# A change to a kernel

A Trainium2 kernel in raw Bass. Each change is traced through the code before it is run; then its result is given, and at the end why.

## The inputs

From the reference program:

~~~python
D_MODEL = 1024
BATCH = 1
SEQ = 512
DEPTH = 2
N_MEM = 256
EPS = 1e-6
HEAD_DIM = 128
RET_HEADS = D_MODEL // (2 * HEAD_DIM)
RET_DK = HEAD_DIM
RET_DV = HEAD_DIM
RET_CHUNK = 128
ROPE_BASE = 10000.0
HG_HEADS = D_MODEL // (2 * HEAD_DIM)
HG_DK = HEAD_DIM
HG_DV = HEAD_DIM
HG_CHUNK = 64
F_FLOOR = 1e-6
DSA_HEADS = D_MODEL // HEAD_DIM
DSA_HD = HEAD_DIM
DSA_BRANCHES = ((128, 1), (512, 4), (2048, 16))
DSA_BLOCK = 128
REL_BUCKETS = 32
REL_MAX_DIST = 2048
XA_HEADS = 4
XA_HD = D_MODEL // XA_HEADS
D_FF = ((8 * D_MODEL // 3 + 127) // 128) * 128
CONV_W = 3
N_EVEN = (DEPTH + 1) // 2
N_ODD = DEPTH // 2
EV_SIZES = (RET_HEADS * RET_DK, RET_HEADS * RET_DK, RET_HEADS * RET_DV, RET_HEADS * RET_DV,
            HG_HEADS * HG_DK, HG_HEADS * HG_DK, HG_HEADS * HG_DV, HG_HEADS * HG_DV)
EV_IN = sum(EV_SIZES)
EV_OUT = RET_HEADS * RET_DV + HG_HEADS * HG_DV
OD_IN = 3 * DSA_HEADS * DSA_HD
OD_OUT = DSA_HEADS * DSA_HD
CTX_LEN = 256
GRID_W = 64
A_GROUPS = 4
def setup_inputs(seed=0):
    out = dict(first_inputs(seed))
    for name, value in second_inputs(seed + 1).items():
        if name != "x":
            out[name + "_2"] = value
    return out
def setup_inputs(seed=0):
    import zlib
    import numpy as np
    out = dict(_drawn_inputs(seed))
    spreads = {}
    factors = {'ev_ret_norm_g': 4.965,
     'ev_hg_norm_g': 4.69,
     'od_q_norm_g': 8.0,
     'od_k_norm_g': 8.0,
     'xa_norm_g': 8.0,
     'xa_mem_norm_g': 8.0,
     'xa_q_norm_g': 8.0,
     'xa_k_norm_g': 8.0,
     'ffn_conv_b': 6.347,
     'norm_mix_w_2': 3.115,
     'norm_ffn_w_2': 3.083,
     'ab_sgu_norm_w_2': 8.0,
     'ab_sgu_b_2': 8.0,
     'ab_rel_bias_2': 8.0,
     'cd_decay_w_fwd_2': 4.219,
     'cd_decay_b_fwd_2': 22.373,
     'cd_decay_w_bwd_2': 3.999,
     'cd_decay_b_bwd_2': 22.876,
     'cd_head_norm_w_2': 8.0}
    for name, (base, spread) in spreads.items():
        noise = np.random.default_rng([zlib.crc32(name.encode()), seed]).standard_normal(out[name].shape)
        drawn = base * np.exp(spread * noise) if base else spread * noise
        out[name] = jnp.asarray(drawn.astype(out[name].dtype))
    for name, factor in factors.items():
        out[name] = (out[name] * factor).astype(out[name].dtype)
    return out
~~~

## The kernel

This version passes the check below. Parts that the changes do not touch are left out, as marked.

~~~python
from contextlib import ExitStack
import numpy as np
import concourse.bass as bass
from concourse import mybir
F32 = mybir.dt.float32
F32R = mybir.dt.float32r
I32 = mybir.dt.int32
ALU = mybir.AluOpType
ACT = mybir.ActivationFunctionType
AX = mybir.AxisListType
P = 128
D = 1024
KD = D // P
SEQ = 512
SIDE = 256
TX = SEQ // P
TS = SIDE // P
TALL = TX + TS
ALL = SEQ + SIDE
# ... lines 20 to 30 left out
GRID_W = 64
N_BUCKETS = 32
WIN = 14
HEADS8 = 8
CHUNK = 64
def shape_constants():
# ... lines 37 to 42 left out
    rot = np.zeros((P, P), f)
# ... lines 44 to 63 left out
    mult = ((delta >= 0) & (delta <= 128)).astype(int) + ((delta >= 0) & (delta % 4 == 0)) + (
        (delta >= 0) & (delta % 16 == 0))
# ... lines 66 to 80 left out
    rot = np.zeros((P, P), f)
# ... lines 82 to 111 left out
        self.nc, self.ins, self.out = nc, ins, out
# ... lines 113 to 149 left out
        self.ps = ctx.enter_context(nc.psum_tensor("ps", [P, 8, BANK], F32))
# ... lines 151 to 156 left out
        self.signals, self.latest, self.entry, self.lane = {}, {"main": {}, "lane": {}}, {}, None
# ... lines 158 to 210 left out
        before = self.whole[-1] if self.whole else None
# ... lines 212 to 215 left out
        elif before in self.sevens:
# ... lines 217 to 311 left out
        if (kk, part) in self.h_ready:
# ... lines 313 to 325 left out
    def share(self, e, x):
        if self.lane:
            a, b = self.lane.span
            self.lane.to(e, a + x * (b - a))
# ... lines 330 to 337 left out
        self.k, self.engine, self.key, self.lane, self.total, self.base, self.held, self._handle = k, engine, key, lane, 0, 0, 0, None
# ... lines 339 to 345 left out
    def up(self, by):
        self.total += by
        if self.engine != "dma":
            self.k.latest[self.lane][self.engine] = (self.handle, self.total)
        return self.handle, by
def stage_sems(k, stage, *names, counts=None):
    lane = "main" if counts is None else "lane"
    lanes = ["main"] if k.lane else ["main", "lane"]
    k.entry = {}
    for x in lanes:
        for e, mark in k.latest[x].items():
            k.entry.setdefault(e, []).append(mark)
    k.loads, k.begun = [x for x in k.loads if len(x[1]) < 4] + k.begun, []
    out = []
    for name in names:
        engine, what = name.split(":")
        key = f"{stage}_{what}" if engine == "dma" else f"{engine}_{what}"
        if lane == "lane":
            key += "_2"
        if key not in k.signals:
            k.signals[key] = Signal(k, engine, key, lane)
        x = k.signals[key]
        x.base = x.held if counts else x.total
        if counts:
            assert what in counts, what
            x.held += counts[what]
            x = Window(x)
        out.append(x)
    return out
# ... lines 375 to 379 left out
    def up(self, by):
        return self.shared.up(by)
# ... lines 382 to 385 left out
        self.span = (0.0, 0.0)
        self.steps = None
        k.lane = self
# ... lines 389 to 393 left out
        for start, last, body, done in self.bodies[e]:
# ... lines 395 to 419 left out
        self.k.lane = None
class Chain:
    def __init__(self, eng, sem):
        self.eng, self.sem, self.n = eng, sem, 0
    def __call__(self, ins):
        self.n += 1
        ins.then_inc(*self.sem.up(1))
        self.eng.wait_ge(*self.sem(self.n))
# ... lines 428 to 431 left out
def weight_plan(k):
    I, first = k.ins, {}
# ... lines 434 to 436 left out
    tiles = lambda w: w.rearrange("(k p) n -> p k n", p=P)
# ... lines 438 to 454 left out
    def mix(w, names):
        for name, c0, c1, rows in names:
            begin(name)
            by_rows(w, KD, c0, c1) if rows else by_columns(w, c0, c1)
# ... lines 459 to 472 left out
        gate, up = I["ffn_w_in"][l][:, 0:D_FF], I["ffn_w_in"][l][:, D_FF:2 * D_FF]
# ... lines 474 to 502 left out
def pipeline(k, name, n, mm, evac, end, banks=tuple(range(8)), owner=None):
    owner = owner or (lambda g: "dve" if g % 2 == 0 else "act")
    nb = len(banks)
    before = lambda g, who: sum(owner(x) == who for x in range(g))
    s_mm_done, s_dve_freed, s_act_freed, s_dve_chain, s_act_chain = stage_sems(k, name, "pe:mm_done", "dve:dve_freed", "act:act_freed", "dve:dve_chain", "act:act_chain")
    block = k.block
    bank = lambda g: k.ps[:, banks[g % nb], :]
# ... lines 510 to 524 left out
        link = Chain(dve, s_dve_chain)
# ... lines 526 to 532 left out
        link = Chain(act, s_act_chain)
# ... lines 534 to 551 left out
    bank = lambda g: k.ps[:, g % nx, :] if g < KD else k.ps[:, 4 + (g - KD) // 2, (g % 2) * SIDE:(g % 2 + 1) * SIDE]
# ... lines 553 to 619 left out
        for g, (kk, part) in enumerate(groups):
# ... lines 621 to 686 left out
    before = lambda g, who: sum(owner(x) == who for x in range(g))
# ... lines 688 to 793 left out
def project_rows(k, name, first, ncols, kt, tiles, evac, evac_on="both", y=None, loads=(), square=False, flow=True,
# ... lines 795 to 802 left out
    before = lambda g, who: sum(owner(x) == who for x in range(g))
# ... lines 804 to 812 left out
    if not lane:
        s_y_hi, s_y_lo, s_chain, s_sq = stage_sems(k, name, "act:y_hi", "dve:y_lo", "dve:chain", "act:sq")
# ... lines 815 to 820 left out
    bank = lambda g: k.ps[:, banks[g % nb], :]
# ... lines 822 to 855 left out
    def take_out(who, eng, i, link=None):
# ... lines 857 to 887 left out
        link = None if lane else Chain(dve, s_chain)
# ... lines 889 to 907 left out
def project_token(k, name, first, ncols, dst, tiles, act_fn=None, loads=(), scaled=None, **where):
# ... lines 909 to 914 left out
def twin_norms(k, lane, heads, gates, sq, factors, gates_ready):
    n = 4
    s_mean, s_centered, s_sq, s_sums, s_rr, s_chain, s_gated, s_done, s_y_hi, s_y_lo = stage_sems(
        k, "ev_norms", "pe:mean", "dve:centered", "act:sq", "pe:sums", "act:rr", "dve:dve_chain", "act:gated", "dve:done",
        "act:y_hi", "dve:y_lo")
    (hq, rq), gain = heads, ("hg_g", "ret_g")
# ... lines 921 to 971 left out
    def _(dve):
        k.join(dve, "pe", "dve", "act", "pool")
        link = Chain(dve, s_chain)
# ... lines 975 to 978 left out
        def weigh(which):
            dve.wait_ge(*s_rr(3 + which))
            for h in range(n):
                x = heads[which][:, h]
                link(dve.scalar_tensor_tensor(x, x, k.col(gain[which], h), factors[which][:, h], ALU.mult, ALU.mult))
# ... lines 984 to 1012 left out
def add_rows(k, gate):
    def evac(who, dve, c, t, bank, link):
        xs = k.X[:, t, c * BANK:(c + 1) * BANK]
        if gate:
            g, bufs = gate(t, c)
# ... lines 1018 to 1024 left out
def out_project(k, name, first, y, kt, gate=None, loads=(), early=(), flow=False, tiles=tuple(range(TX)),
# ... lines 1026 to 1030 left out
    span = slice(tiles[0] * P, (tiles[-1] + 1) * P)
    starts = starts or range(0, kt, KQ)
    size = lambda q: min(KQ, kt - starts[q])
    s_used, s_added, s_y_hi, s_y_lo, s_chain, s_sq = stage_sems(
# ... lines 1035 to 1052 left out
    bank = lambda c, t: k.ps[:, bank_of(c, t), :]
# ... lines 1054 to 1170 left out
        link = Chain(dve, s_chain)
# ... lines 1172 to 1228 left out
        self.bank, self.value, self.xn = bank, value, xn
        self.ts = TX if part == "x" else TS
        self.w = self.ts * P
        self.span = slice(0, SEQ) if part == "x" else slice(SEQ, ALL)
# ... lines 1233 to 1275 left out
    def __init__(self, k, name, l, which, added, rows, banks, values=None):
# ... lines 1277 to 1284 left out
        self.banks = banks
# ... lines 1286 to 1342 left out
def out_both(k, name, first, side_first, y, kt, gate, loads, l, which, early=(), values=None, fetched=None, ahead=None):
# ... lines 1344 to 1350 left out
    s_used, s_added, s_y_hi, s_y_lo, s_side_hi, s_side_lo, s_side_used, s_side_added, s_chain = stage_sems(
# ... lines 1352 to 1447 left out
    def _(act):
# ... lines 1449 to 1462 left out
        for q in range(nk):
            if q >= len(early):
# ... lines 1465 to 1468 left out
                act.copy(main_hi(q), main_rows(q)).then_inc(*s_y_hi.up(1))
# ... lines 1470 to 1494 left out
        link = Chain(dve, s_chain)
# ... lines 1496 to 1552 left out
        self.k, self.after, self.banks, self.seen = k, after, banks, []
# ... lines 1554 to 1565 left out
        ins = pe.matmul(k.ps[:, self.banks[0], :], k.ones[:], k.sum_of_squares, start=True, stop=True)
# ... lines 1567 to 1594 left out
        self.after, self.banks, self.seen = after, banks, []
# ... lines 1596 to 1598 left out
        for kk in range(KD):
# ... lines 1600 to 1687 left out
def out_columns(k, name, first, quarters, home, gain, loads=(), flow=True):
# ... lines 1689 to 1691 left out
    s_used, s_added, s_y_hi, s_y_lo = stage_sems(k, name, "pe:used", "dve:dve_freed", "act:y_hi", "dve:y_lo")
# ... lines 1693 to 1697 left out
    done = lambda m: s_used(n - 1 + m)
# ... lines 1699 to 1731 left out
    def _(act):
        k.join(act, "pe", "dve", "act", "pool")
        for q in range(nk):
            if q in fresh:
# ... lines 1736 to 1738 left out
                act.copy(k.slots[:, at[0]:at[0] + len(at), 0, :], src).then_inc(*s_y_hi.up(1))
# ... lines 1740 to 1775 left out
    bank = lambda h: k.ps[:, base + h % 4, 0:w]
# ... lines 1777 to 1848 left out
        link = Chain(dve, s_dve_chain)
# ... lines 1850 to 1887 left out
def attention(k, name, units, nk, scores, table, v_of, width, out_of, bufs, end=0):
# ... lines 1889 to 1897 left out
    s_scores, s_logits, s_negmax, s_exp, s_recip, s_transposed, s_pt, s_pv, s_out = stage_sems(k, name, "pe:scores", "dve:logits", "dve:negmax", "act:exp", "dve:recip", "pe:transposed", "act:pt", "pe:pv", "dve:out")
# ... lines 1899 to 1904 left out
    def _(pe):
        k.join(pe, "pe", "dve", "act", "pool")
        def do_scores(u):
# ... lines 1908 to 1910 left out
            scores(pe, h, it, [sbank(u, 0), sbank(u, 1)]).then_inc(*s_scores.up(1))
# ... lines 1912 to 1920 left out
        def do_pv(u):
            h, it = units[u]
            pe.wait_ge(*s_pt(ev[u]))
            if u >= 2:
                pe.wait_ge(*s_out(u - 1))
# ... lines 1926 to 1928 left out
            ins.then_inc(*s_pv.up(1))
# ... lines 1930 to 1937 left out
    def _(dve):
# ... lines 1939 to 1960 left out
        def take_out(u):
            h, it = units[u]
            r = sm(2, u)
            dve.wait_ge(*s_pv(u + 1))
            dve.reciprocal(r, sm(1, u)).then_inc(*s_recip.up(1))
            dve.wait_ge(*s_recip(u + 1))
            dve.tensor_scalar(out_of(h, it), k.ps[:, 6 + u % 2, 0:width], r, None, ALU.mult).then_inc(*s_out.up(1))
# ... lines 1968 to 1973 left out
    def _(act):
        def copy_pt(u):
            h, it = units[u]
            act.wait_ge(*s_transposed(u + 1))
            if u >= 2:
                act.wait_ge(*s_pv(u - 1))
# ... lines 1980 to 1996 left out
def attention_across(k, name, units, nk, scores, table, v_of, chunks, bufs, first, ready, values, homes):
# ... lines 1998 to 2001 left out
    s_scores, s_logits, s_negmax, s_exp, s_recip, s_diag, s_turned, s_pt, s_pv, s_hi, s_lo = stage_sems(
# ... lines 2003 to 2017 left out
    def _(pe):
# ... lines 2019 to 2028 left out
        def mix(u):
            h, it = units[u]
            pe.wait_ge(*s_pt(u + 1))
            for mark in values if u == 0 else ():
                pe.wait_ge(*mark)
            for c in range(chunks):
                if it == 0 and h < sets:
                    k.wait_bank(pe, obank(h, c))
            if it == 0 and h >= sets:
                pe.wait_ge(*s_lo(chunks * (h - sets + 1)))
            for c in range(chunks):
                for kt in range(nb(u)):
                    ins = pe.matmul(k.ps[:, obank(h, c), it * P:(it + 1) * P], v_of(h, kt, c), PT[:, u % 2, kt, :],
                                    start=kt == 0, stop=kt == nb(u) - 1)
            ins.then_inc(*s_pv.up(1))
        def score(u):
            if u >= len(score_banks):
                pe.wait_ge(*read(u - len(score_banks) + 1))
            else:
                k.wait_bank(pe, score_banks[u])
            if u % TX == 0:
                pe.wait_ge(*ready[units[u][0]])
            scores(pe, *units[u], sbank(u)).then_inc(*s_scores.up(1))
# ... lines 2052 to 2061 left out
    def _(dve):
        def largest(u):
# ... lines 2064 to 2066 left out
            if table:
# ... lines 2068 to 2070 left out
                dve.tensor_tensor(src, sbank(u), table(h, it), ALU.add).then_inc(*s_logits.up(1))
# ... lines 2072 to 2096 left out
    def _(act):
        def copy_pt(u):
            act.wait_ge(*s_turned(u + 1))
            if u >= 2:
                act.wait_ge(*s_pv(u - 1))
            act.copy(PT[:, u % 2, 0:nb(u), :].rearrange("p a b -> p (a b)"), tbank(u)).then_inc(*s_pt.up(1))
        def high(h):
            act.wait_ge(*s_pv(TX * h + TX))
            for c in range(chunks):
                act.copy(k.slots[:, homes[chunks * h + c], 0, :], k.ps[:, obank(h, c), :]).then_inc(*s_hi.up(1))
        for u in range(n + 4):
            if u < n:
# ... lines 2109 to 2113 left out
                src = L[:, u % 2, 0:nk(units[u][1])] if table else sbank(u)
# ... lines 2115 to 2131 left out
def attention_pairs(k, name, units, wide, scores, table, v_of, out_of, bufs, end=0, ahead=None):
    L, Pb, PT, diag, recips = bufs
# ... lines 2134 to 2139 left out
    s_scores, s_side, s_logits, s_negmax, s_exp, s_recip, s_diag, s_turned, s_pt, s_ptd, s_pv, s_recips, s_out = stage_sems(
        k, name, "pe:scores", "act:side", "dve:logits", "dve:negmax", "act:exp", "dve:recip", "dve:diag", "pe:transposed",
        "act:pt", "dve:pt_dve", "pe:pv", "act:recips", "dve:out")
    s_ahead_hi, s_ahead_lo = stage_sems(k, name, "act:ahead_hi", "dve:ahead_lo") if ahead else (None, None)
    block = k.block
    both = lambda x, m: x.rearrange("p (h n) -> p h n", h=2)[:, :, 0:m]
# ... lines 2146 to 2154 left out
    def _(pe):
        k.join(pe, "pe", "dve", "act", "pool")
        def score(u):
            if wide:
                for j in range(2):
                    if u:
                        pe.wait_ge(*s_logits(2 * u + j - 1))
                    scores(pe, *units[u], j, main(u, j), 0, SEQ).then_inc(*s_scores.up(1))
                if u:
                    pe.wait_ge(*s_side(u))
            elif u >= 2:
                pe.wait_ge(*s_exp(2 * (u - 1)))
            for j in range(2):
                ins = scores(pe, *units[u], j, xbanks(u)[:, j], SEQ, ALL)
            ins.then_inc(*s_scores.up(1))
# ... lines 2170 to 2177 left out
        def mix(u):
            p, it = units[u]
            pe.wait_ge(*s_pt((turns - 1 if wide else 1) * (u + 1)))
            if wide:
                pe.wait_ge(*s_ptd(u + 1))
            pe.wait_ge(*s_diag(u + 1))
            if it == 0 and p:
                pe.wait_ge(*s_out(p))
            a = it * P
            for kt in range(nb):
                for j in range(2):
                    pe.matmul(k.ps[64 * j:64 * j + 64, 6, a:a + P], v_of(2 * p + j, kt), PT[:, u % 2, j * nb + kt, :],
                              start=kt == 0, stop=kt == nb - 1)
            for j in range(2):
                ins = pe.matmul(k.ps[64 * j:64 * j + 64, 7, a:a + P], k.ones[:, 0:64], diag[:, u % 3, j, :], start=True,
                                stop=True)
            ins.then_inc(*s_pv.up(1))
        for u in range(n + 3):
            if u < n:
                score(u)
            if 2 <= u <= n + 1:
                turn_tiles(u - 2)
            if u >= 3:
                mix(u - 3)
    @block.vector
    def _(dve):
        def largest(u):
            p, it = units[u]
            if wide:
                if u >= 2:
                    dve.wait_ge(*s_exp(2 * (u - 1)))
                for j in range(2):
                    dve.wait_ge(*s_scores(3 * u + j + 1))
                    dve.tensor_tensor(both(L[:, u % 2], SEQ)[:, j], main(u, j), table(p, it)[:, j], ALU.add).then_inc(*s_logits.up(1))
# ... lines 2212 to 2218 left out
        def weights(u):
# ... lines 2220 to 2222 left out
            if u >= 3:
                dve.wait_ge(*s_pv(u - 2))
            dve.tensor_tensor(diag[:, u % 3], ap(k.ident, 0, [[0, 2], [1, P]]), ap(sm(2, u), 0, [[1, 2], [0, P]]),
                              ALU.mult).then_inc(*s_diag.up(1))
        def copy_pt(u):
            dve.wait_ge(*s_turned(turns * (u + 1)))
            if u >= 2:
                dve.wait_ge(*s_pv(u - 1))
            dve.tensor_copy(PT[:, u % 2, 8:12].rearrange("p a b -> p (a b)"), tbank(u, 2)).then_inc(*s_ptd.up(1))
        def take_out(p):
            dve.wait_ge(*s_recips(p + 1))
            dve.tensor_tensor(out_of(p), k.ps[:, 6, 0:per * P], recips[:, p % 2, 0:per * P],
                              ALU.mult).then_inc(*s_out.up(1))
# ... lines 2236 to 2249 left out
    def _(act):
        def copy_pt(u, g):
            if u >= 2 and g == 0:
                act.wait_ge(*s_pv(u - 1))
            act.wait_ge(*s_turned(turns * u + g + 1))
            act.copy(PT[:, u % 2, 4 * g:4 * g + 4].rearrange("p a b -> p (a b)"), tbank(u, g)).then_inc(*s_pt.up(1))
# ... lines 2256 to 2265 left out
        def sums(p):
            act.wait_ge(*s_pv(per * (p + 1)))
            if p >= 2:
                act.wait_ge(*s_out(p - 1))
            act.copy(recips[:, p % 2, 0:per * P], k.ps[:, 7, 0:per * P]).then_inc(*s_recips.up(1))
        for u in range(n + 4):
            if u >= 4 and (u - 3) % per == 0:
                sums((u - 3) // per - 1)
            if wide and u < n:
# ... lines 2275 to 2277 left out
                act.copy(both(L[:, u % 2], ALL)[:, :, SEQ:ALL], xbanks(u)).then_inc(*s_side.up(1))
# ... lines 2279 to 2284 left out
            if ahead and 1 <= u < 1 + KQ:
                act.copy(ahead[1][:, u - 1], ahead[0][:, u - 1]).then_inc(*s_ahead_hi.up(1))
    if ahead:
        k.bank_free, k.h_ready = {6: s_out(n // per), 7: s_recips(n // per)}, {}
# ... lines 2289 to 2293 left out
def turn(k, name, O, nf, tiles, dst, end=0):
# ... lines 2295 to 2314 left out
def setup(k):
    I = k.ins
# ... lines 2317 to 2338 left out
    def _(act):
# ... lines 2340 to 2342 left out
        act.copy(w_hi[:, low], raw[:, low]).then_inc(k.split_hi, 1)
        act.wait_ge(*s_cols(16))
        for i in range(4):
# ... lines 2346 to 2348 left out
            if i == 0:
                k.wait_landed(act, 0)
                act.copy(w_hi[:, high], raw[:, high]).then_inc(k.split_hi, 1)
# ... lines 2352 to 2394 left out
    def _(sp):
        sp.wait_ge(*s_copied(1))
        sp.dma_start(k.scratch, row).then_inc(*s_stored.up(16))
        k.loading(s_stored(16))
    for b in range(2):
        k.bank_free[b] = s_copied(1)
def rotary(k, name, tiles, table, bufs, banks=tuple(range(8))):
    cos, sin, rot = table[:, 0:SEQ], table[:, SEQ:2 * SEQ], table[:, 2 * SEQ:2 * SEQ + P]
    def mm(pe, g, bank):
        return pe.matmul(bank, rot, tiles[g], start=True, stop=True)
    def evac(who, dve, g, bank, link):
        x, b = tiles[g], bufs[:, g % 2, :]
        link(dve.tensor_tensor(b, bank, sin, ALU.mult))
# ... lines 2408 to 2429 stand in the diff
                pe.wait_ge(*s_out(h - 1))
            for j in range(TX):
                pe.wait_ge(*s_decayed(4 * h + j + 1))
# ... lines 2433 to 2465 stand in the diff
    masks, start = consts
    work, states, kdT, sc, last = bufs
    n_heads, nc = 4, SEQ // CHUNK
    halves = (8, 16, 32)
    s_sums, s_ages, s_weighed, s_state, s_marked, s_chain = stage_sems(
        k, "hg", "dve:hg_sums", "dve:hg_ages", "dve:hg_weighed", "dve:core_state", "dve:hg_marked", "dve:core_chain")
    s_exp, s_turned_out, s_out, s_scored, s_turned, s_kv, s_mixed, s_cleared = stage_sems(
        k, "hg", "act:hg_exp", "act:core_turned_out", "act:core_out", "pe:core_scored", "pe:core_turned", "pe:core_kv",
        "pe:core_mixed", "pool:hg_cleared")
    block = k.block
    kv_at = lambda c: k.ps[:, 3 + c % 2, c // 2 * P:(c // 2 + 1) * P]
    half = lambda x, n, which: x.rearrange("p (b two n) -> p b two n", two=2, n=n)[:, :, which]
    blocks = lambda x: x.rearrange("p (j t) -> p j t", j=TX)
    @block.gpsimd
    def _(pool):
        k.join(pool, "pe", "dve", "act", "pool")
        pool.memset(sc[0], 0.0)
        pool.memset(sc[1], 0.0).then_inc(*s_cleared.up(1))
    @block.tensor
    def _(pe):
        k.share("pe", 0.1)
        k.join(pe, "pe", "dve", "act", "pool")
        def score(h):
            a = work[h % 2]
            for lv in range(4):
                k.share("pe", 0.2 * h + 0.2 + 0.02 * lv if h else 0.0)
                pe.wait_ge(*s_weighed(6 * h + (2, 3, 4, 5)[lv]))
                if h or lv >= 2:
                    pe.wait_ge(*s_marked(4 * h + lv - 1))
                left, right = (a[:, 1], a[:, 0]) if lv == 0 else (a[:, 1 + lv], a[:, 1 + lv])
                for j in range(TX):
                    c = slice(j * P, (j + 1) * P)
                    ins = pe.matmul(k.ps[:, lv % 2, c], left[:, c], right[:, c], start=True, stop=True)
                ins.then_inc(*s_scored.up(1))
# ... lines 2500 to 2516 left out
        def mix(h):
            pe.wait_ge(*s_marked(4 * h + 4))
            pe.wait_ge(*s_state(h + 1))
            pe.wait_ge(*s_weighed(6 * h + 6))
            if h:
                pe.wait_ge(*s_out(h))
            for j in range(TX):
                c = slice(j * P, (j + 1) * P)
                pe.matmul(k.ps[:, 5, c], v[:, j, h * P:(h + 1) * P], sc[h % 2][:, c], start=True, stop=False)
                for c in range(max(1, 2 * j), 2 * j + 2):
                    t = slice(c * CHUNK, (c + 1) * CHUNK)
                    ins = pe.matmul(k.ps[:, 5, t], states[:, h % 2, c], work[h % 2][:, 6, t], start=False,
                                    stop=c % 2 == 1)
            ins.then_inc(*s_mixed.up(1))
        k.share("pe", 0.238)
        turn_keys(0)
        score(0)
# ... lines 2534 to 2536 left out
        for h in range(n_heads):
# ... lines 2538 to 2541 left out
            mix(h)
            if h + 1 < n_heads:
                chunk_states(h + 1)
                score(h + 1)
        k.share("pe", 1)
    @block.scalar
    def _(act):
        k.join(act, "pe", "dve", "act", "pool")
        def grow(h):
# ... lines 2551 to 2560 left out
            for x, n in enumerate(halves):
# ... lines 2562 to 2564 left out
        def turn_out(h):
# ... lines 2566 to 2568 left out
            act.copy(kdT[:, h % 2].rearrange("p a b -> p (a b)"), k.ps[:, 2, :]).then_inc(*s_turned_out.up(1))
# ... lines 2570 to 2576 left out
        for h in range(n_heads):
# ... lines 2578 to 2585 left out
            act.copy(y[:, h, :], k.ps[:, 5, :]).then_inc(*s_out.up(1))
        k.share("act", 1)
    @block.vector
    def _(dve):
        k.join(dve, "pe", "dve", "act", "pool")
        link = Chain(dve, s_chain)
        def ages(h):
# ... lines 2593 to 2602 left out
            for i, n in enumerate(halves):
# ... lines 2604 to 2609 left out
        def weigh(h):
            a = work[h % 2]
            dve.wait_ge(*s_exp(8 * h + 5))
            dve.tensor_tensor(a[:, 1], a[:, 1], key[:, h], ALU.mult)
            dve.tensor_tensor(a[:, 0], a[:, 0], q[:, h], ALU.mult).then_inc(*s_weighed.up(1))
            for x, n in enumerate(halves):
                dve.wait_ge(*s_exp(8 * h + 6 + x))
                t = a[:, 2 + x]
                dve.tensor_tensor(half(t, n, 0), half(t, n, 0), half(key[:, h], n, 0), ALU.mult)
                dve.tensor_tensor(half(t, n, 1), half(t, n, 1), half(q[:, h], n, 1), ALU.mult).then_inc(*s_weighed.up(1))
            dve.tensor_tensor(a[:, 6], a[:, 6], q[:, h], ALU.mult).then_inc(*s_weighed.up(1))
        def mark(h):
# ... lines 2622 to 2625 left out
            for lv in range(4):
                k.share("dve", 0.2 + 0.2 * h + 0.02 * lv)
                dve.wait_ge(*s_scored(4 * h + lv + 1))
                dve.copy_predicated(blocks(sc[h % 2]), ap(masks[:, lv], 0, [[0, TX], [1, P]]),
# ... lines 2630 to 2646 left out
        weigh(0)
        for h in range(n_heads):
# ... lines 2649 to 2654 left out
            if h + 1 < n_heads:
                weigh(h + 1)
# ... lines 2657 to 2659 left out
def hgrn_gates(k, f, key):
# ... lines 2661 to 2663 left out
    s_exp, s_sig, s_ln, s_mx, s_f, s_chain = stage_sems(k, "hg_f", "act:exp", "act:sig", "act:ln", "dve:mx", "dve:f",
# ... lines 2665 to 2679 left out
    def _(dve):
        k.join(dve, "pe", "dve", "act", "pool")
        link = Chain(dve, s_chain)
# ... lines 2683 to 2709 left out
def even_mixer(k, W):
    scales = Scales(k, "ev_scale", 1, (6, 7))
    rows = (lambda a, b: k.scale[:, a:b], scales)
    A, S = Arena(k), Arena(k, k.region(8, 4))
    side = k.X[:, TX:TALL, :].rearrange("p t d -> p (t d)")
    n, six, two = 4, (0, 1, 2, 3, 4, 5), (6, 7)
    hq, f, key, hv = A(n, SEQ), A(n, SEQ), A(n, SEQ), A(TX, 512)
    rq, rk, rv = A(n, SEQ), A(n, SEQ), A(TX, 512)
# ... lines 2718 to 2720 left out
    kdT, sc = A(2, TX, P), [S(SEQ), A(SEQ)]
    states = side.rearrange("p (a b c) -> p a b c", a=2, b=8)
    A.at = at
    decay, rope, tmp = A(n, SEQ), A(2 * SEQ + P), A(2, SEQ)
    scs = [side[:, 0:10 * P], A(10 * P)]
    hg, rg = key, f
    project_feature(k, "hg_qf", W["hg_qf"], 1024, lambda m, a, b: (hq if m < 4 else f)[:, m % 4, a:b], (0, SEQ),
                    banks=six, rows=rows, asides=[scales])
    early_loads(k, "hg", [(masks.rearrange("p a b -> p (a b)"), k.ins["hg_pairs"]), (start, k.ins["hg_start"])])
    lane = Lane(k)
# ... lines 2731 to 2733 left out
    project_token(k, "ret_v", W["ret_v"], 1, lambda i, t: rv[:, t, :], range(TX), lane=lane, banks=(4, 5, 6, 7),
                  scaled=scales)
    project_feature(k, "ret_qk", W["ret_qk"], 1024, lambda m, a, b: (rq if m < 4 else rk)[:, m % 4, a:b], (0, SEQ),
                    lane=lane, banks=two, rows=rows)
    hg_ready = project_feature(k, "hg_g", W["hg_g"], 512, lambda m, a, b: hg[:, m, a:b], (0, SEQ), lane=lane, banks=two,
                               hold=lambda: over["recurrence"], rows=rows)
    rg_ready = project_feature(k, "ret_g", W["ret_g"], 512, lambda m, a, b: rg[:, m, a:b], (0, SEQ), lane=lane,
                               banks=(6, 7, 4, 5), rows=rows)
    lane.all_to(0.5)
    hgrn_gates(k, f, key)
    lane.all_to(5)
    lane.span = (5.5, 16)
    last = k.stat[:, 40:56].rearrange("p (a b) -> p a b", a=2)
    hgrn_core(k, hq, key, f, hv, hq, (masks, start), (work, states, kdT, sc, last))
# ... lines 2748 to 2757 stand in the diff
                lambda m: k.col("xa_g0", m), loads=[(k.MT[:], k.ins["memT"].rearrange("(k p) n -> p k n", p=P))])
def memory_attention(k, W, l):
    side = k.side_home = (4, 8)[l]
    A = Arena(k)
    q, mk, mv = A(KD, SEQ), A(KD, SIDE), A(TS, D)
    Pb, PT, sq, diag = A(3, SIDE), A(2, TS, P), A(4, SEQ), A(2, P)
    rr, rr2 = A(4, SEQ), A(4, SIDE)
    side_squares, side_sum, side_scale = A(2, SIDE), A(SIDE), A(SIDE)
    row = A(640 + HEADS8 + 640)
    if l == 0:
        picked = early_loads(k, "picks", [(row[0:N_BUCKETS, 640:640 + HEADS8], k.ins["rel_bias"]),
                                 (row[0:N_BUCKETS, 640 + HEADS8:], k.ins["bucket"])])
# ... lines 2770 to 2775 left out
    lane = Lane(k)
# ... lines 2777 to 2782 left out
    lane.span = (2, 8.9)
# ... lines 2784 to 2787 left out
    lane.span = (9, 12)
# ... lines 2789 to 2794 left out
    def scores(pe, h, it, bank):
# ... lines 2796 to 2798 left out
    mixed = attention_across(k, f"xa{l}", units, lambda it: SIDE, scores, None,
# ... lines 2800 to 2802 left out
    out_columns(k, f"xao{l}", W[f"xa_o{l}"], [mixed[0:KQ], mixed[KQ:]], list(range(8)), lambda m: k.col(f"ffn_g{l}", m))
def conditions(k):
# ... lines 2805 to 2809 left out
    def _(act):
        for i, name in enumerate(("c", "cc")):
            act.activation(k.conditions[:, :, i], k.col(name, 0, 8), ACT.Silu).then_inc(*s_silu.up(1))
    k.conditions_ready = s_cleared(1), s_silu(2)
def conv_ffn(k, W, l):
# ... lines 2815 to 2826 left out
    s_zeroed, s_gate, s_up, s_copied, s_chain, s_conv, s_gelu, s_product = stage_sems(k, f"conv{l}", "dve:zeroed", "pe:gate", "pe:up", "dve:copied", "dve:chain", "dve:conv", "act:gelu", "dve:product")
# ... lines 2828 to 2832 left out
    bank = lambda four: k.ps[:, 5 + four % 2, 0:P]
# ... lines 2834 to 2901 left out
    def _(act):
        k.hi_until(act, chunk(0) + 1)
        done = 0
        for m in range(KF + 1):
            while done < 12 and MOD_AT[done] < 2 * m:
# ... lines 2907 to 2909 left out
                act.copy(rows[:, done % 2], bank(done)).then_inc(*s_rows.up(1))
# ... lines 2911 to 2919 left out
            if 10 <= m < 10 + KQ:
                act.wait_ge(*s_product(m - 9))
                act.copy(part[0][:, m - 10], act_t[:, m - 10]).then_inc(*s_y_hi.up(1))
# ... lines 2923 to 2927 left out
    def _(dve):
        k.join(dve, "pe", "dve", "act", "pool")
        link = Chain(dve, s_chain)
# ... lines 2931 to 2937 left out
        done = 0
# ... lines 2939 to 2981 left out
    if l == 0:
        ring = [[4, 5, 6, 7], [0, 1, 2, 3]]
        rest = [(act_t[:, at:min(KF, at + KQ)], ring[i % 2][0:KF - at]) for i, at in enumerate(SHORT_INSIDE[1:])]
# ... lines 2985 to 2991 left out
def odd_mixer(k, W):
# ... lines 2993 to 2997 left out
    U, mult, L, rr2 = A(HEADS8, SEQ), A(SEQ), A(2, SEQ), A(4, SEQ)
# ... lines 2999 to 3004 left out
    lane = Lane(k)
# ... lines 3006 to 3010 left out
    lane.span = (0, 1)
# ... lines 3012 to 3016 left out
    lane.span = (1, 8.9)
# ... lines 3018 to 3021 left out
    lane.span = (10, 16)
# ... lines 3023 to 3029 left out
    mixed = attention_across(k, "od", units, lambda it: (it + 1) * P,
# ... lines 3031 to 3035 left out
    out_columns(k, "odo", W["od_out"], [mixed[0:KQ], mixed[KQ:]], [4, 5, 6, 7, 0, 1, 2, 3], lambda m: k.col("xa_g1", m))
# ... lines 3037 to 3047 left out
def sgu(k, A_tables, uT, va, banks, span):
    wT, bb, tmp, junk = A_tables
# ... lines 3050 to 3075 left out
    k.lane.span = span
# ... lines 3077 to 3103 left out
    bank = lambda g: k.ps[:, banks[g % 2], 0:w]
# ... lines 3105 to 3125 left out
def ab_mixer(k, W):
# ... lines 3127 to 3131 left out
    wT, bb, tmp, junk = A(4, P), A(4, P), A(2, SEQ), A(SEQ)
# ... lines 3133 to 3139 left out
    table, cmask, diag = A(HEADS8, WIN, GRID_W), A(GRID_W), A(3, 2, P)
    lane = Lane(k)
# ... lines 3142 to 3145 left out
    lane.span = (0, 3)
# ... lines 3147 to 3149 left out
    lane.span = (13, 19)
# ... lines 3151 to 3154 left out
    def scores(first):
# ... lines 3156 to 3172 left out
def fourier(k, y, part, tab, chan, gg, ft, lane, banks):
# ... lines 3174 to 3177 left out
    done = {step: x + 1 for x, step in enumerate(steps)}
    s_group, s_out, s_lo = stage_sems(k, "dft", "pe:dft_group", "act:dft_out", "dve:dft_lo",
                                      counts={"dft_group": n, "dft_out": n + 1, "dft_lo": 1})
    bank = lambda x: k.ps[:, banks[x % 2], :]
    def multiply(pe):
        for x, (over, i) in enumerate(steps):
            if x >= 2:
                pe.wait_ge(*s_out(x - 1))
# ... lines 3186 to 3195 left out
            else:
                pe.wait_ge(*s_out(done["time", 2 * i + 1]))
# ... lines 3198 to 3201 left out
    def take_out(act):
        for x, (over, i) in enumerate(steps):
# ... lines 3204 to 3207 left out
            act.copy(gg[:, i % 4] if over == "time" else y[:, i], bank(x)).then_inc(*s_out.up(1))
        yield n
        act.wait_ge(*s_out(n))
        act.copy(part[0], y).then_inc(*s_out.up(1))
    def low_parts(dve):
        yield n
        dve.wait_ge(*s_out(n + 1))
# ... lines 3215 to 3220 left out
def gla_decay(k, al, a_low, decw, tmp, span):
# ... lines 3222 to 3230 left out
    k.lane.span = span
# ... lines 3232 to 3234 left out
    def _(dve):
        k.join(dve, "pe", "dve", "act", "pool")
        for m in range(4):
            dve.scalar_tensor_tensor(tmp[:, m], al[:, m], -1.0, al[:, m], ALU.mult, ALU.min).then_inc(*s_neg.up(1))
        dve.wait_ge(*s_neg(4))
        k.share("dve", 0.5)
        for m in range(4):
            dve.wait_ge(*s_log(m + 5))
            dve.scalar_tensor_tensor(al[:, m], al[:, m], 0.0, tmp[:, m], ALU.min, ALU.subtract).then_inc(*s_sum.up(1))
        k.share("dve", 1)
    @block.scalar
    def _(act):
        k.join(act, "pe", "dve", "act", "pool")
        for m in range(4):
            act.wait_ge(*s_neg(m + 1))
            act.activation(tmp[:, m], tmp[:, m], ACT.Exp).then_inc(*s_log.up(1))
        k.share("act", 0.5)
        for m in range(4):
            act.wait_ge(*s_log(m + 1))
            act.activation(tmp[:, m], tmp[:, m], ACT.Ln, bias=k.ones[:, 0:1]).then_inc(*s_log.up(1))
# ... lines 3255 to 3275 left out
def gla_core(k, qk, cum, v, consts, bufs, entry, end):
# ... lines 3277 to 3279 left out
    sc = lambda h: qk[:, 2 * h, 0:SEQ]
    fill = lambda e, what: k.lane.to(e, GLA_FILL[what])
    nc = ALL // CHUNK
    s_queries, s_keys, s_pushed, s_state, s_masked, s_chain = stage_sems(
        k, "gla", "dve:gla_queries", "dve:gla_keys", "dve:gla_pushed", "dve:core_state", "dve:gla_masked",
        "dve:core_chain")
    s_exp, s_turned_out, s_out, s_turned, s_kv, s_scored, s_mixed = stage_sems(
# ... lines 3287 to 3297 left out
    def _(pe):
        k.join(pe, "pe", "dve", "act", "pool", entry=entry)
        fill("pe", "first")
        for pair in range(2):
            for back in range(2):
# ... lines 3303 to 3306 left out
                elif pair:
                    pe.wait_ge(*s_out(2))
# ... lines 3309 to 3330 left out
            for back in range(2):
# ... lines 3332 to 3337 left out
                ins.then_inc(*s_scored.up(1))
# ... lines 3339 to 3355 left out
    def _(act):
# ... lines 3357 to 3363 left out
        def turn_out(pair, back):
# ... lines 3365 to 3368 left out
            act.copy(kdT[:, back, 0:4].rearrange("p a b -> p (a b)"), k.ps[:, 0, :]).then_inc(*s_turned_out.up(1))
            act.wait_ge(*s_turned(2 * x + 2))
            act.copy(kdT[:, back, 4:6].rearrange("p a b -> p (a b)"), k.ps[:, 1, 0:SIDE]).then_inc(*s_turned_out.up(1))
        def take_out(pair):
            act.wait_ge(*s_mixed(pair + 1))
            for h in range(2):
                act.copy(cum[:, 2 * pair + h, 0:SEQ], k.ps[:, h, :]).then_inc(*s_out.up(1))
# ... lines 3376 to 3395 left out
    def _(dve):
        k.join(dve, "pe", "dve", "act", "pool", entry=entry)
        link = Chain(dve, s_chain)
        def weigh(pair, back):
            x = 2 * pair + back
            i = 2 * back + pair
            dve.wait_ge(*s_exp(2 * x + 1))
            dve.tensor_tensor(qe[:, i], q[:, pair, 0:SEQ], grown[:, back, 0:SEQ], ALU.mult).then_inc(*s_queries.up(1))
            dve.wait_ge(*s_exp(2 * x + 2))
            dve.tensor_tensor(ke[:, i], ke[:, i], key[:, pair], ALU.mult).then_inc(*s_keys.up(1))
            dve.wait_ge(*s_keys(x + 1))
            if pair:
                dve.wait_ge(*s_turned(2 * x - 2))
            end = 0 if back else CHUNK - 1
            dve.tensor_tensor(kd[:, back].rearrange("p (c n) -> p c n", n=CHUNK),
                              ke[:, i].rearrange("p (c n) -> p c n", n=CHUNK),
                              ap(grown[:, back], end, [[CHUNK, nc], [0, CHUNK]]), ALU.mult).then_inc(*s_pushed.up(1))
# ... lines 3413 to 3431 left out
        def mask(pair, h):
# ... lines 3433 to 3435 left out
            dve.wait_ge(*s_scored(2 * pair + 1))
            link(dve.tensor_tensor(dst, k.ps[:, marks(h)[0], :].rearrange("p (j t) -> p j t", j=TX),
                                   ap(now, 0, [[0, TX], [1, P]]), ALU.mult))
            dve.wait_ge(*s_scored(2 * pair + 2))
# ... lines 3440 to 3452 left out
def cd_mixer(k, W, norm):
# ... lines 3454 to 3457 left out
    a_low, decw, rope, tmp = A(ALL), A(512), A(2 * SEQ + P), A(4 * ALL)
# ... lines 3459 to 3468 left out
    lane = Lane(k)
# ... lines 3470 to 3473 left out
    lane.span = (0, 2)
    gla_decay(k, al, a_low, decw, tmp.rearrange("p (a b) -> p a b", a=4), (2, 4.5))
    lane.span = (4.5, 7)
    rotary(k, "cd_rot", [qk[:, m, 0:SEQ] for m in range(4)], rope, tmp[:, 0:2 * SEQ].rearrange("p (a b) -> p a b", a=2),
           banks=(0, 1))
    lane.span = (7, 8.5)
# ... lines 3480 to 3489 left out
    lane = Lane(k)
# ... lines 3491 to 3501 left out
def swiglu_seven(k, W, norm):
# ... lines 3503 to 3517 left out
    span = lambda part: slice(0, SEQ) if part == 0 else slice(SEQ, ALL)
# ... lines 3519 to 3522 left out
    mixed = [A(KQ, w) for _ in range(8)]
# ... lines 3524 to 3539 left out
    bank = lambda m, x: k.ps[:, 3 * (m % 2) + x, 0:w]
    pair = lambda of, r: [of(x, r) for x in (k.hi, k.lo)]
    mix = lambda i: [threes(mixed_r[2 * i]), threes(mixed_r[2 * i + 1])]
# ... lines 3543 to 3546 left out
    done = lambda m, i: s_seven(7 * (m - PLAIN) + i + 1)
# ... lines 3548 to 3560 left out
    def _(sp):
        k.stream(sp, first + PLAIN)
        for m, part in plain:
            sp.wait_ge(*s_product(nth[m, part]))
            sp.dma_start(k.act_rows[m, :, span(part)], plain_t[part]).then_inc(*s_stored.up(16))
# ... lines 3566 to 3604 left out
    def _(act):
# ... lines 3606 to 3611 left out
        def mix_high(i):
            act.wait_ge(*s_mixed(i))
            act.copy(mixed_r[2 * i], mixed[2 * i + 1]).then_inc(*s_mixed_hi.up(1))
# ... lines 3615 to 3637 left out
        for m in range(PLAIN, KF):
# ... lines 3639 to 3645 left out
            act.copy(one, bank(m, 0)).then_inc(*s_taken.up(1))
# ... lines 3647 to 3649 left out
            if last:
                act.wait_ge(*stored(KQ + 3))
                act.copy(k.hi[:, low, 0:SEQ], early_rows).then_inc(*s_y_hi.up(1))
# ... lines 3653 to 3811 left out
def swiglu(k, W, l, norm=None):
    tiles = list(range(TALL if l == 0 else TX))
# ... lines 3814 to 3828 left out
    span = lambda part: slice(0, SEQ) if part == 0 else slice(SEQ, ALL)
# ... lines 3830 to 3987 left out
    ins = {n[3:]: nc.dram_tensor(n, a.shape, mybir.dt.from_np(a.dtype), kind="ExternalInput").ap()
           for n, a in arrays.items()}
# ... lines 3990 to 3993 left out
~~~

## The check

Each version is built for the chip and then run in the instruction-level simulator with its race detector on. The run must end, and the outputs must be finite and agree with the reference within bounds. A version can fail by a data race, a semaphore race, a deadlock, NaN or inf, wrong values, a read of memory that it has not written, or a refusal by the build. The simulator fills memory that was never written with NaN and refuses most reads of bytes that still belong to an earlier tile. The race detector takes semaphore waits and drains, with what follows from them, as order. Queue order serves between TensorE's matmuls and transposes, except in the row-tile case below; on another engine it does not order a compute instruction's write after an earlier compute instruction's read, whatever the distance. It also counts as data races, when nothing orders them, two engines on one PSUM bank and 32-partition quadrant, reads included; two matmuls from different row tiles of one tiling mode into one bank and quadrant; and two Pool instructions in which different Q7 cores both read or both write the same 16 partitions, the cores being counted from each operand's start partition. A wait on an engine's compute instruction covers its earlier compute instructions. Most reads of SBUF or PSUM bytes last written under another tensor's name are refused, padding included.

## Change 1, to the kernel above

~~~diff
--- before.py
+++ after.py
@@ -2408,22 +2408,30 @@
         link(dve.tensor_tensor(x, x, cos, ALU.mult))
         return dve.tensor_tensor(x, x, b, ALU.add)
     pipeline(k, name, len(tiles), mm, evac, 0, owner=lambda g: "dve", banks=banks)
-def retention_core(k, q, kk, v, decay, scs, y):
+def rotated_retention(k, q, kk, v, decay, table, bufs, scs, y):
+    cos, sin, rot = table[:, 0:SEQ], table[:, SEQ:2 * SEQ], table[:, 2 * SEQ:2 * SEQ + P]
     n = 4
-    s_scored, s_pv, s_decayed, s_out = stage_sems(k, "ret", "pe:scores", "pe:pv", "dve:logits", "act:out")
+    tiles = [x[:, h] for h in range(n) for x in (q, kk)]
+    s_swapped, s_freed, s_chain, s_rotated, s_scored, s_pv, s_decayed, s_out = stage_sems(
+        k, "ret", "pe:mm_done", "dve:dve_freed", "dve:dve_chain", "dve:done", "pe:scores", "pe:pv", "dve:logits", "act:out")
     block = k.block
     at = lambda j: sum(SEQ - i * P for i in range(j))
     sc = lambda h, j: scs[h % 2][:, at(j):at(j) + SEQ - j * P]
+    swap_bank = k.ps[:, 3, :]
+    bank = lambda j: k.ps[:, (0, 1, 2, 1)[j], 3 * P:SEQ] if j == 3 else k.ps[:, j, 0:SEQ - j * P]
     @block.tensor
     def _(pe):
-        k.share("pe", 0.02)
         k.join(pe, "pe", "dve", "act", "pool")
+        def swap(i):
+            if i:
+                pe.wait_ge(*s_freed(i))
+            pe.matmul(swap_bank, rot, tiles[i], start=True, stop=True).then_inc(*s_swapped.up(1))
         def score(h):
+            pe.wait_ge(*s_rotated(2 * h + 2))
             for j in range(TX):
-                k.share("pe", (h + j / TX) / 5)
                 if h:
                     pe.wait_ge(*s_decayed(4 * (h - 1) + j + 1))
-                pe.matmul(k.ps[:, j, 0:SEQ - j * P], kk[:, h, j * P:(j + 1) * P], q[:, h, j * P:SEQ], start=True,
+                pe.matmul(bank(j), kk[:, h, j * P:(j + 1) * P], q[:, h, j * P:SEQ], start=True,
                           stop=True).then_inc(*s_scored.up(1))
         def mix(h):
             if h >= 2:
@@ -2433,33 +2441,42 @@
                 ins = pe.matmul(k.ps[:, 4 + h % 2, j * P:SEQ], v[:, j, h * P:(h + 1) * P], sc(h, j), start=j == 0,
                                 stop=j == TX - 1)
             ins.then_inc(*s_pv.up(1))
-        for h in range(n + 1):
-            if h < n:
-                score(h)
-            if h:
-                k.share("pe", (h + 0.9) / 5)
-                mix(h - 1)
-        k.share("pe", 1)
+        for share, step, x in ((0, swap, 0), (0, swap, 1), (0.06, swap, 2), (0.22, score, 0), (0.22, swap, 3),
+                               (0.3, swap, 4), (0.42, score, 1), (0.42, swap, 5), (0.5, mix, 0), (0.55, swap, 6),
+                               (0.65, score, 2), (0.68, swap, 7), (0.76, mix, 1), (0.85, score, 3), (0.93, mix, 2),
+                               (1, mix, 3)):
+            k.share("pe", share)
+            step(x)
     @block.vector
     def _(dve):
         k.join(dve, "pe", "dve", "act", "pool")
-        for h in range(n):
+        link = Chain(dve, s_chain)
+        def rotate(i):
+            x, b = tiles[i], bufs[:, i % 2, :]
+            dve.wait_ge(*s_swapped(i + 1))
+            dve.tensor_tensor(b, swap_bank, sin, ALU.mult).then_inc(*s_freed.up(1))
+            link(dve.tensor_tensor(x, x, cos, ALU.mult))
+            dve.wait_ge(*s_freed(i + 1))
+            dve.tensor_tensor(x, x, b, ALU.add).then_inc(*s_rotated.up(1))
+        def weigh(h):
             for j in range(TX):
-                k.share("dve", (h + j / TX) / 5)
                 dve.wait_ge(*s_scored(4 * h + j + 1))
                 if h >= 2 and j == 0:
                     dve.wait_ge(*s_pv(h - 1))
-                dve.tensor_tensor(sc(h, j), k.ps[:, j, 0:SEQ - j * P], decay[:, h, 0:SEQ - j * P],
-                                  ALU.mult).then_inc(*s_decayed.up(1))
+                dve.tensor_tensor(sc(h, j), bank(j), decay[:, h, 0:SEQ - j * P], ALU.mult).then_inc(*s_decayed.up(1))
+        for share, step, x in ((0, rotate, 0), (0.05, rotate, 1), (0.15, rotate, 2), (0.22, rotate, 3), (0.3, weigh, 0),
+                               (0.35, rotate, 4), (0.45, rotate, 5), (0.5, weigh, 1), (0.6, rotate, 6), (0.7, rotate, 7),
+                               (0.8, weigh, 2), (0.9, weigh, 3)):
+            k.share("dve", share)
+            step(x)
         k.share("dve", 1)
     @block.scalar
     def _(act):
         k.join(act, "pe", "dve", "act", "pool")
-        for h in range(n):
-            k.share("act", (h + 1) / 5)
+        for h, share in enumerate((0.5, 0.76, 0.93, 1)):
+            k.share("act", share)
             act.wait_ge(*s_pv(h + 1))
             act.copy(y[:, h], k.ps[:, 4 + h % 2, :]).then_inc(*s_out.up(1))
-        k.share("act", 1)
 def ap(base, offset, dims):
     return bass.AP(base.tensor, base.offset + offset, [list(base.ap[0])] + dims)
 def hgrn_core(k, q, key, lf, v, y, consts, bufs):
@@ -2748,10 +2765,8 @@
     over["recurrence"] = list(k.latest["main"].values())
     early_loads(k, "ret", [(rope, k.ins["rope"]), (decay, k.ins["decay"])])
     lane.all_to(17)
-    lane.span = (17, 18.5)
-    rotary(k, "ret_rot", [rq[:, h] for h in range(n)] + [rk[:, h] for h in range(n)], rope, tmp, banks=six)
-    lane.span = (18.5, 20.5)
-    retention_core(k, rq, rk, rv, decay, scs, rq)
+    lane.span = (17, 20.5)
+    rotated_retention(k, rq, rk, rv, decay, rope, tmp, scs, rq)
     part = twin_norms(k, lane, (hq, rq), (hg, rg), tmp, (hv, decay), [sum((x(h) for h in range(n)), []) for x in (hg_ready, rg_ready)])
     conditions(k)
     out_columns(k, "ev_out", W["ev_out"], [part, (rq, [4, 5, 6, 7])], [0, 1, 2, 3, 8, 9, 10, 11],
~~~

### Trace

1. The hunks, in order.
 - `retention_core` becomes `rotated_retention`, which takes `table` and `bufs` and gains the signals mm_done, dve_freed, dve_chain and done.
 - New PSUM placement: `swap_bank` is bank 3. `bank(j)` puts j = 0, 1, 2 in banks 0, 1, 2, and j = 3 in bank 1, columns 384:512.
 - PE: `swap(i)` is added, `score` waits on `s_rotated` and writes `bank(j)`, and an explicit interleaved schedule replaces the loop.
 - DVE: `rotate(i)` is added and `weigh(h)` reads `bank(j)`; they run on their own interleaved schedule.
 - ACT: only the lane shares change.
 - Caller: the separate `rotary` call and one span are removed. The new call passes `rope` and `tmp`.

2. Shapes and operands. j = 0 is 512 wide in bank 0. j = 1 is 384 wide, columns 0:384 of bank 1. j = 2 is 256 wide in bank 2. j = 3 is `SEQ - 3 * P` = 128 wide, and `3*P:SEQ` is also 128 wide. Columns are therefore disjoint inside bank 1. Each score matmul has `start=True, stop=True`, so a second start clearing bits in bank 1 loses no partial sum: the Trainium skill's PSUM page says bits are cleared, not data. `rotate` reads one PSUM input (`swap_bank`) and one SBUF input (`sin`), which is legal for VectorE.

3. Tiles order: `[x[:, h] for h in range(n) for x in (q, kk)]` gives q0, k0, q1, k1, and so on. `score(h)` waits `s_rotated(2*h + 2)`: 2, 4, 6, 8. Head h's two tiles are indices 2h and 2h+1, so the counts match.

4. Rotation hazards. `swap(i)` waits `s_freed(i)`, the multiply that read bank 3 for tile i-1, so bank 3 is safe. `rotate(i)` waits `s_swapped(i + 1)` before altering x in place, so PE has finished reading x. The final add waits for both the chain and `s_freed(i + 1)`. Does `bufs[:, i % 2]` suffer a write after an earlier read? Rotate(2) writes buffer 0, read by rotate(0)'s add. Rotate(1)'s Chain wait on its cos multiply lies between them and covers that add. This closes.

5. Progress. PE: swap 0, 1, 2, score 0, swap 3, 4, score 1, swap 5, mix 0, swap 6, score 2, swap 7, mix 1, score 3, mix 2, mix 3. DVE: rotate 0..3, weigh 0, rotate 4, 5, weigh 1, rotate 6, 7, weigh 2, weigh 3. Swap 3 needs freed 3 (rotate 2). Swap 4 needs freed 4 (rotate 3). Score 1 needs rotated 4 and decayed 1..4 (weigh 0). Weigh 1 needs scored 5..8. Mix 0 needs decayed 4. Swap 7 needs freed 7 (rotate 6). Weigh 2 needs s_pv(1) (mix 0). Weigh 3 needs s_pv(2) (mix 1), and mix 1 needs decayed 8. Mix 2 and 3 need s_out(1) and s_out(2) from ACT. No cycle appears among these waits.

6. Bank 1 now holds two tiles per head. Can PE write j = 3 of head h while DVE reads j = 1 of the same head? In head 0, `weigh(0)` comes after `rotate(3)`, which waits `s_swapped(4)`. Swap 3 is issued after all of score 0, and a wait on PE covers its earlier matmuls. That pairing is ordered. Head 1: rotate 5 waits for swap 5, issued after score 1, so it closes. Head 2: rotate 7 waits for swap 7, issued after score 2, so it closes too.

7. Head 3 has no rotate between. `weigh(3)` j = 1 waits `s_scored(14)`, the second matmul of score 3, and its s_pv(2) wait concerns mix 1, which precedes score 3. The fourth matmul, value 16, writes bank 1 columns 384:512 after waiting only `s_decayed(12)`, which is weigh(2) j = 3. DVE's read of bank 1 columns 0:384 and PE's write into bank 1 have no semaphore between them in either direction. Different columns do not help: the PSUM page of the Trainium skill counts any two engines on one bank and quadrant as a collision.

8. The opposite pairing: PE's j = 1 of head h+1 against DVE's read of j = 3 of head h. For score 1, j = 1: `pe.wait_ge(*s_decayed(4 * (h - 1) + j + 1))` gives s_decayed(2), which is weigh(0) j = 1. Weigh(0) j = 3 reads bank 1 and increments to 4. Does another wait cover it? `s_rotated(4)` is rotate 3, before weigh 0 on DVE. Swap 4's `s_freed(4)` is also in rotate 3. Neither covers it. So after decayed reaches 2, PE writes bank 1 while DVE may still have j = 2 and j = 3 ahead of it.
 The same shape recurs. Score 2 j = 1 waits decayed 6, while weigh(1) j = 3 is decayed 8; swap 6 waits freed 6 (rotate 5, before weigh 1), and mix 0 waits only decayed 4. Score 3 j = 1 waits decayed 10, while weigh(2) j = 3 is decayed 12, and mix 1 reaches only decayed 8.

9. Could lane work emitted by `k.share` supply the order? Its bodies are left out. Within one `score` call there is no share, so nothing falls between its four matmuls. For step 7, lane work on DVE just before weigh 3 could rest on PE work only up to the share before score 3, unless it waited on PE lane work issued at 0.93 or later. No printed line makes it do so. In the old form each j had its own bank, so the per-j decayed wait was exact.

10. Remaining places. `scs[h % 2]` reuse: weigh(2) waits s_pv(1) and weigh(3) waits s_pv(2), so both are closed. ACT writes `y[:, h]`, which is `rq`, after s_pv(h + 1), which covers the score reading that head's q. Mix uses banks 4 and 5 as before, with `s_out(h - 1)` guarding reuse.

11. Weighing. Rotation, counts, buffers and progress hold. Sharing bank 1 between j = 1 and j = 3 leaves TensorE writes and VectorE reads of one bank and all quadrants unordered, met first at score 1 j = 1 against weigh 0 j = 3, and again inside head 3. Data columns stay disjoint or guarded, so values need not be wrong, but the race detector counts the bank conflict. A data race is the forecast.

Verdict before the run: it fails with a data race (chance of passing: 5 in 100).

### Result

The version failed with a data race.

~~~text
PsumBankConflict: PSUM bank conflict (core 0): PE WRITE(ps) and the earlier DVE READ(ps) both use PSUM bank 1, partitions 0-31, and nothing orders them: the earlier instruction is DVE instruction #220 and engine PE is only synchronized with DVE instructions through #218.
Prior Instruction I-1880 : DVE TensorTensor wait:S[pe_scores]>=4 out=[dt.float32@X_set+5248:[[6144, 128], [1, 128]]] in=[dt.float32@ps_set+896:[[4096, 128], [1, 128]], dt.float32@arena_set+14336:[[20480, 128], [1, 128]]] op=AluOpType.mult  update:S[dve_logits]++1
Current Instruction I-1720 :  PE Matmult wait:S[dve_logits]>=2 out=[dt.float32@ps_set+512:[[4096, 128], [1, 384]]] in=[dt.float32@arena_set+8832:[[20480, 128], [1, 384]], dt.float32@arena_set+10880:[[20480, 128], [1, 128]]] start_tensor_calc=True stop_tensor_calc=True tile_size=(128, 128) tile_position=(0, 0)  update:S[pe_scores]++1
~~~

## Trying a fix

Steps 7 and 8 found this. PE's `wait:S[dve_logits]>=2`, `ps_set+512`, is score 1, j = 1; DVE #220, `ps_set+896`, is weigh 0, j = 3, while PE knows DVE only through #218. A repair that leaves j = 3 in bank 1 must order both directions, including head 3's last matmul.

~~~diff
--- before.py
+++ after.py
@@ -2431,5 +2431,5 @@
             for j in range(TX):
                 if h:
-                    pe.wait_ge(*s_decayed(4 * (h - 1) + j + 1))
+                    pe.wait_ge(*s_decayed(4 * (h - 1) + (4 if j == 1 else j + 1)))
                 pe.matmul(bank(j), kk[:, h, j * P:(j + 1) * P], q[:, h, j * P:SEQ], start=True,
                           stop=True).then_inc(*s_scored.up(1))
@@ -2461,5 +2461,5 @@
         def weigh(h):
             for j in range(TX):
-                dve.wait_ge(*s_scored(4 * h + j + 1))
+                dve.wait_ge(*s_scored(4 * h + (4 if j == 1 else j + 1)))
                 if h >= 2 and j == 0:
                     dve.wait_ge(*s_pv(h - 1))
~~~

Score h, j = 1 now waits for all four products of head h - 1, and weigh h, j = 1 waits for all four matmuls of head h, so neither engine meets the other in bank 1. Score h never needs weigh h, and its j = 3 already waited for the same total, so no cycle arises. No count changes. The remaining risk is left-out lane work on banks 4 to 7, whose placement against `mix` moved with the new shares. Chance of passing: 83 in 100.

The patched version passed the check.

The run confirms that the two longer waits together clear the check; it tested neither hunk alone, and the patched version was not run on a chip. The patch cures the fault. It gives up the overlap of the next head's j = 1 and j = 2 score matmuls with the last products of `weigh`. The DVE wait adds needed order in head 3; in heads 0 to 2 the rotations already gave it. The lane risk in the forecast was a guess at left-out lines.

## Why change 1 failed

The Trainium skill's PSUM page gives the deciding rule: it measured TensorE writes against VectorE reads colliding at disjoint columns of a bank × quadrant, so on a chip the write and the read would collide if they overlapped in time. Before the change, `k.ps[:, j, 0:SEQ - j * P]` gave each j its own bank, so the wait for product j of the previous head covered the last read of the whole bank.

The trace in hindsight. The forecast was right. Step 8 decided it, and the run reported the pair that it names first. Step 9 rested on left-out lane code; the result settles that doubt for score 1 against weigh 0. The reverse pairing inside head 3 (step 7) and the later heads of step 8 are not shown by the failing run, since the message names only one pair. The patched version orders them all by its two waits, while j = 3 stays in bank 1.

To carry over. When a change packs two PSUM tiles into one bank on the same 32-partition quadrants, recheck each per-tile wait against the other engine's last access to either tile, in both directions; disjoint columns give no protection, while different quadrants do.
